# A change to a kernel

A Trainium2 kernel in Tile. Each change is traced through the code before it is run; then its result is given, and at the end why.

## The inputs

From the reference program:

~~~python
D_MODEL = 1024
BATCH = 1
SEQ = 512
DEPTH = 1
DEC_BATCH = 1
DEC_SEQ = 1024
PAST_LEN = 128
D_FF = 2816
MIX_WIDTH = D_MODEL
RG_WIDTH = D_MODEL // 4
RG_HEADS = 4
RG_BW = RG_WIDTH // RG_HEADS
RG_C = 8.0
CONV_W = 4
CONV_LEFT = 2
ATT_HEADS = 4
HEAD_DIM = D_MODEL // 16
ATT_WIDTH = ATT_HEADS * 2 * HEAD_DIM
F_WIDTH = MIX_WIDTH - RG_WIDTH - ATT_WIDTH
F_GROUPS = 4
F_GW = F_WIDTH // F_GROUPS
Q_BLOCK = 128
SPLITS = [RG_WIDTH, 2 * RG_WIDTH, 2 * RG_WIDTH + ATT_WIDTH, 2 * RG_WIDTH + 2 * ATT_WIDTH, 2 * RG_WIDTH + 3 * ATT_WIDTH]
V_OFF = 2 * RG_WIDTH + 2 * ATT_WIDTH
IN_WIDTH = 2 * RG_WIDTH + 3 * ATT_WIDTH + F_WIDTH
ALPHA = (2.0 * DEPTH) ** 0.25
BETA = (8.0 * DEPTH) ** -0.25
LN_EPS = 1e-5
NORM_EPS = 1e-5
kernel_name = 'hymba_rglru_diffattn_fnet_macaron_encoder'
~~~

The reference program's inputs, by name, type and shape:

~~~text
x_prompt: float32 [1, 512, 1024]
x_sample: float32 [1, 1024, 1024]
ln_g: float32 [1, 3, 1024]
ln_b: float32 [1, 3, 1024]
ffn1_wg: float32 [1, 1024, 2816]
ffn1_wu: float32 [1, 1024, 2816]
ffn1_wd: float32 [1, 2816, 1024]
ffn2_wg: float32 [1, 1024, 2816]
ffn2_wu: float32 [1, 1024, 2816]
ffn2_wd: float32 [1, 2816, 1024]
w_in: float32 [1, 1024, 2304]
conv_w: float32 [1, 4, 256]
conv_b: float32 [1, 256]
rg_wa: float32 [1, 2, 4, 64, 64]
rg_ba: float32 [1, 2, 256]
rg_wx: float32 [1, 2, 4, 64, 64]
rg_bx: float32 [1, 2, 256]
rg_lambda: float32 [1, 2, 256]
lambda_qk: float32 [1, 4, 64]
subln_g: float32 [1, 128]
w_out: float32 [1, 1024, 1024]
~~~

## The kernel

This version passes the check below. Parts that the changes do not touch are left out, as marked.

~~~python
import math
from contextlib import ExitStack, contextmanager
from itertools import chain, cycle, islice
import numpy as np
import concourse.bacc as bacc
import concourse.bass as bass
import concourse.tile as tile
from concourse import mybir
from concourse.bass_utils import run_bass_kernel_spmd
from concourse.masks import make_identity
dt = mybir.dt
F32, F32R, F16, BF16 = dt.float32, dt.float32r, dt.float16, dt.bfloat16
AF = mybir.ActivationFunctionType
ALU = mybir.AluOpType
PSUM = bass.MemoryType.PSUM
DRAM = bass.MemoryType.DRAM
P = 128
D = 1024
KD = D // P
FF = 2816
CH = 512
SEQS = (512, 1024)
RG, HEADS, HD = 256, 4, 64
ATT = HEADS * 2 * HD
FW, FGW = 256, 64
ALPHA = 2.0 ** 0.25
EPS = 1e-5
LAM_INIT = 0.8 - 0.6 * math.exp(0.0)
OFF_Q, OFF_K, OFF_V, OFF_F = 2 * RG, 2 * RG + ATT, 2 * RG + 2 * ATT, 2 * RG + 3 * ATT
PASSES = ((0, 0), (0, 1), (1, 0))
DIST0 = 896
NCH, TPC = 3, CH // P
QC = 256
EARLY, LATE = 3, 2
RPACE = lambda n: 2 * n
FIRST = 30
PACE = lambda n: 2 + 2.4 * n + max(0, n - 14) * (0.8 - 2.4)
AHEAD = {(q, h): 2 + ((q, h) == (9, 2)) for q in range(2) for h in range(HEADS)}
RATE = (8, 1)
STORE = lambda nc, t: nc.sync
FN = 256
BATCH = 4
POOLED = lambda t: t % 2 == 0
MIXER = lambda nc, q, qb: nc.vector
LOOK = (2, 3)
CHUNKS = ((0, 0), (1, 0), (1, CH))
SLOTS = {"xt": 6, "w": 5, "x": 6, "p": 2, "a": 5, "b": 2, "d": 2}
TURNS, TURNS_LATE = "axaxapaxaxapx", "apaxaapax"
MIXER_SLOTS = {"r": 2, "m": 4}
FFN_SLOTS = {"t": 6, "h": 5}
MIXER_BANKS = {"big": 3, "mm": 2}
FFN_BANKS = {"up": 4, "big": 2}
ROWS = sum(SEQS) // P
HALF = ROWS // 2
HT = HALF // 2 * P
UNITS = 5
PAIR = 2 * P
NP = FF // PAIR
SEVEN = range(7)
STAGE = 2
PREP = 3
SCRATCH = 2048
SQ_SCALE = 2.0 ** 64
def f32(ap):
    return ap.bitcast(F32)
def run(steps):
    for _ in steps:
        pass
class Steps:
    def __init__(self, *parts):
        self.parts, self.done = chain(*parts), 0
    def __iter__(self):
        return self
    def __next__(self):
        self.done += 1
        return next(self.parts)
def along(steps, others, share):
    for n, _ in enumerate(steps):
        while others.done < int(share(n)):
            next(others, None)
    run(others)
class Kernel:
    def __init__(self, tc, ins, outs):
        self.tc, self.nc, self.ins, self.outs = tc, tc.nc, ins, outs
    def slot(self, tag, shape, dtype=F32):
        if tag == "any":
            tag = next(self.turns)
        elif tag == "any_b":
            tag = next(self.turns_b)
        pool, bufs = (self.shared, SLOTS) if tag in SLOTS else (self.pool, self.slots)
        return pool.tile([P] + shape, dtype, tag=tag, name=tag, bufs=bufs[tag])
    def psum(self, tag, shape):
        return self.ps.tile([P] + shape, F32, tag=tag, name=tag, bufs=self.banks[tag])
    @contextmanager
    def phase(self, name, slots, banks):
        with self.tc.tile_pool(name=name, bufs=1, reuse_waits="tile") as self.pool, \
                self.tc.tile_pool(name=f"{name}_ps", bufs=1, space=PSUM, reuse_waits="tile") as self.ps:
            self.slots, self.banks, self.raw = slots, banks, "r" if "r" in slots else "a"
            yield
    def tiny(self, tag, shape):
        return self.small.tile([P] + shape, F32, tag=tag, name=tag)
    def split(self, hi, lo, src):
        self.nc.scalar.copy(hi, src)
        self.nc.vector.tensor_sub(lo, src, f32(hi))
    def mm3(self, out, lhs, rhs, first, last, onto=False):
        for n, (l, r) in enumerate(PASSES):
            self.nc.tensor.matmul(out, lhs(l), rhs(r), start=first and n == 0, stop=last and n == 2, skip_group_check=onto)
    def weights(self, src):
        _, a, b = src.shape
        raw = self.slot(self.raw, [a, b])
        self.nc.sync.dma_start(raw, src)
        w = self.slot("w", [2, a, b], F32R)
        self.split(w[:, 0], w[:, 1], raw)
        return w
    def transposed(self, xt, col, x):
        ps = self.psum("big", [KD, P])
        for k in range(KD):
            self.nc.tensor.transpose(ps[:, k, :], x[:, k * P:(k + 1) * P], self.ident)
        self.split(xt[0][:, :, col:col + P], xt[1][:, :, col:col + P], ps)
    def load_rows(self, src, tag):
        xs = []
        for row in src:
            x = self.slot(tag, [D])
            self.nc.sync.dma_start(x, row)
            xs.append(x)
        return xs
    def columns(self, rows):
        made = []
        def get():
            if not made:
                made.append([self.slot("xt", [KD, CH], F32R) for _ in range(2)])
                for t, x in enumerate(rows()):
                    self.transposed(made[0], t * P, x)
            return made[0]
        return get
    def columns_to(self, rows, to):
        for t, row in enumerate(rows):
            x, = self.load_rows([row], "p")
            yield
            xt = [self.slot("a", [KD, P], F32R) for _ in range(2)]
            self.transposed(xt, 0, x)
            for l in range(2):
                self.nc.sync.dma_start(f32(to[l])[:, :, t * P:(t + 1) * P], f32(xt[l]))
            yield
    def columns_from(self, src):
        made = []
        def get():
            if not made:
                made.append([self.slot("xt", [KD, CH], F32R) for _ in range(2)])
                for x, l in zip(made[0], src):
                    self.nc.sync.dma_start(f32(x), f32(l))
            return made[0]
        return get
    def ln_params(self, i, tag):
        ps = [self.slot(tag, [D]) for _ in range(2)]
        for p, n in zip(ps, ("ln_g", "ln_b")):
            self.nc.sync.dma_start(p, self.ins[n][0][i:i + 1, :].to_broadcast([P, D]))
        return ps
    def layer_norm(self, rows, sums, params, dst=None, part=range(TPC)):
        nc = self.nc
        for t0 in part[::BATCH]:
            ts = range(t0, min(t0 + BATCH, part.stop))
            n = len(ts)
            st = self.tiny("st", [3, TPC])[:, :, :n]
            mean, var, rs = (st[:, i] for i in range(3))
            if sums.shape[2] > 1:
                nc.vector.tensor_reduce(mean, sums[:, t0:t0 + n], axis=mybir.AxisListType.X, op=ALU.add)
                nc.vector.tensor_scalar(mean, mean, -1.0 / D, None, op0=ALU.mult)
            else:
                nc.vector.tensor_scalar(mean, sums[:, t0:t0 + n, 0], -1.0 / D, None, op0=ALU.mult)
            for t in ts:
                k = t - t0
                nc.scalar.activation(self.slot("b", [D], BF16), rows[t], AF.Square, bias=mean[:, k:k + 1],
                                     accum_out=var[:, k:k + 1])
            nc.vector.tensor_scalar(var, var, 1.0 / D, EPS / ALPHA ** 2, op0=ALU.mult, op1=ALU.add)
            nc.gpsimd.tensor_tensor(rs, var, self.mhalf[:, :n], op=ALU.pow)
            for t in ts:
                a, k = rows[t], t - t0
                nc.vector.scalar_tensor_tensor(a, a, mean[:, k:k + 1], params[0], op0=ALU.add, op1=ALU.mult)
            for t in ts:
                a, k = rows[t], t - t0
                if POOLED(t):
                    nc.scalar.activation(a, a, AF.Identity, scale=rs[:, k:k + 1])
                    nc.gpsimd.tensor_add(a, a, params[1])
                else:
                    nc.vector.scalar_tensor_tensor(a, a, rs[:, k:k + 1], params[1], op0=ALU.mult, op1=ALU.add)
                if dst is not None:
                    STORE(nc, t).dma_start(dst[t], a)
    def seven(self, rows, store, order, add):
        nc = self.nc
        h = KD // 2
        for n, r in order:
            x, y = rows(r)
            xa, xb, ya, yb = x[:, :CH], x[:, CH:], y[:, :CH], y[:, CH:]
            if n == 2:
                add.tensor_tensor(xa, ya, xa, op=ALU.subtract)
            elif n == 3:
                add.tensor_tensor(xa, yb, xa, op=ALU.subtract)
            elif n == 5:
                add.tensor_tensor(ya, yb, ya, op=ALU.subtract)
            elif n == 6:
                add.tensor_tensor(xb, xb, xa, op=ALU.subtract)
            v = (xb, xa, xa, xa, yb, ya, xb)[n]
            ps = self.psum("big", [KD, P])[:, :h]
            for k in range(h):
                nc.tensor.transpose(ps[:, k, :], v[:, k * P:(k + 1) * P], self.ident)
            store(n, r, ps)
            yield
    def operands(self):
        xt = [self.slot("xt", [UNITS, 2, HT], F32R) for _ in range(6)]
        h = KD // 2
        def pieces(n):
            done = 0
            while done < h:
                u = n * h + done
                m = min(h - done, UNITS - u % UNITS)
                yield done, done + m, xt[u // UNITS][:, u % UNITS:u % UNITS + m]
                done += m
        def store(n, r, ps):
            for k0, k1, to in pieces(n):
                to = to[:, :, :, r * P:(r + 1) * P]
                self.split(to[:, :, 0], to[:, :, 1], ps[:, k0:k1])
        def operand(n, k):
            u = n * h + k
            return xt[u // UNITS][:, u % UNITS]
        return pieces, store, operand
    def operands_to(self, rows, scr, order):
        def store(n, r, ps):
            e = self.slot("a", [KD // 2, 2, P], F32R)
            self.split(e[:, :, 0], e[:, :, 1], ps)
            self.nc.sync.dma_start(f32(scr[n])[:, :, :, r * P:(r + 1) * P], f32(e))
        return self.seven(rows, store, order, self.nc.vector)
    def operands_from(self, scr):
        pieces, _, operand = self.operands()
        for n in SEVEN:
            for k0, k1, to in pieces(n):
                self.nc.sync.dma_start(f32(to), f32(scr[n])[:, k0:k1])
        return operand
    def pairs(self, src):
        held = {}
        def get(r):
            if r not in held:
                held.clear()
                held[r] = self.load_rows([src[r], src[r + HALF // 2]], "p")
            return held[r]
        return get
    def ffn(self, n, which, src, dst, scr, first=False, beside=iter(()), staged=iter(()), meanwhile=iter(())):
        nc = self.nc
        h = KD // 2
        wg, wu, wd = (self.ins[f"ffn{n}_{w}"][0] for w in ("wg", "wu", "wd"))
        sums = self.consts.tile([P, 2, HALF, 1], F32, name=f"sums{n}")
        def load(p):
            ws = []
            for w in (wg, wu):
                raw = self.slot("w", [KD, PAIR])
                nc.sync.dma_start(raw, w[:, p * PAIR:(p + 1) * PAIR].rearrange("(k p) f -> p k f", p=P))
                ws.append(raw)
            return ws
        def load_down(p):
            out = []
            for i in range(2):
                f0 = p * PAIR + i * P
                w = self.slot("w", [2, D], F32R)
                for c0 in range(0, D, CH):
                    raw = self.slot("d", [CH])
                    nc.sync.dma_start(raw, wd[f0:f0 + P, c0:c0 + CH])
                    self.split(w[:, 0, c0:c0 + CH], w[:, 1, c0:c0 + CH], raw)
                out.append(w)
            return out
        class Weights:
            def __init__(s, raw, room=None):
                s.room = room or (lambda: self.slot("b", [h, P]))
                s.a11, s.a21 = raw[:, :h, :P], raw[:, :h, P:]
                s.a12, s.a22 = raw[:, h:, :P], raw[:, h:, P:]
            def made(s, k):
                if k == 0:
                    x = s.a12
                elif k == 1:
                    x = s.a11
                elif k == 2:
                    x = s.s1 = s.room()
                    nc.vector.tensor_add(x, s.a21, s.a22)
                elif k == 3:
                    x = s.s2 = s.room()
                    nc.vector.tensor_sub(x, s.s1, s.a11)
                elif k == 4:
                    x = s.s1
                    nc.vector.tensor_sub(x, s.a12, s.s2)
                elif k == 5:
                    x = s.s2
                    nc.vector.tensor_sub(x, s.a11, s.a21)
                else:
                    x = s.a22
                w = self.slot("a", [2, h, P], F32R)
                self.split(w[:, 0], w[:, 1], x)
                return w
        def quarter():
            return self.slot("t", [HT])
        def product(ps, w, k, onto=False):
            for c in range(h):
                x = operand(k, c)
                self.mm3(ps, lambda l: w[:, l, c, :], lambda r: x[:, r], not onto and c == 0, c == h - 1, onto)
        def up(m, w, got, between):
            b = self.psum("up", [CH])[:, :HT]
            product(b, w(), 0)
            yield
            a = self.psum("up", [CH])[:, :HT]
            product(a, w(), 1)
            s = quarter()
            nc.scalar.copy(s, a)
            nc.vector.tensor_add(s, s, b)
            out(m, got, 0, 0, s)
            yield
            c = self.psum("up", [CH])[:, :HT]
            product(c, w(), 2)
            p5 = quarter()
            nc.scalar.copy(p5, c)
            between()
            yield
            product(a, w(), 3, True)
            s = quarter()
            nc.scalar.copy(s, a)
            yield
            product(c, w(), 4, True)
            nc.vector.tensor_add(s, s, c)
            out(m, got, 0, 1, s)
            between()
            yield
            product(a, w(), 5, True)
            nc.scalar.copy(s2 := quarter(), a)
            nc.vector.tensor_add(s2, s2, p5)
            out(m, got, 1, 1, s2)
            between()
            yield
            product(a, w(), 6, True)
            out(m, got, 1, 0, a)
            yield
        def out(m, got, i, j, x):
            if m == 0:
                g = x if (i, j) != (1, 0) else quarter()
                nc.scalar.activation(g, x, AF.Silu)
                got[i, j] = g
            else:
                g = got[i, j]
                nc.vector.tensor_mul(g, g, x)
                ht = self.slot("h", [2, HT], F32R)
                self.split(ht[:, 0], ht[:, 1], g)
                got[i, j] = ht
        def down(got, ws, t, last):
            j, sl = t // 3, slice(t % 3 * P, (t % 3 + 1) * P)
            pd = self.psum("big", [D])
            for dh in range(2):
                cols = slice(dh * CH, (dh + 1) * CH)
                for i in range(2):
                    self.mm3(pd[:, cols], lambda l: got[i, j][:, l, sl], lambda r: ws[i][:, r, cols], i == 0, i == 1)
            acc = {"accum_out": sums[:, half, t, :]} if last else {}
            nc.vector.scalar_tensor_tensor(accs[t], pd, 0.5 / ALPHA, accs[t], op0=ALU.mult, op1=ALU.add, **acc)
        def norm(half, accs, parts):
            params = self.ln_params(which, "p")
            for part in parts:
                self.layer_norm(accs, sums[:, half], params, dst[half * HALF:(half + 1) * HALF], part)
                yield
        def prepared(todo):
            made = []
            def get():
                while todo and len(made) <= PREP:
                    w, k = todo.pop(0)
                    made.append(w.made(k))
                return made.pop(0)
            return get
        ready = iter(())
        if first:
            rows = self.load_rows(src[:HALF], "x")
            raws = load(0)
            _, store, operand = self.operands()
            ready = self.seven(lambda r: rows[r::3], store, [(k, r) for k in SEVEN for r in range(3)], nc.gpsimd)
            run(islice(ready, 6))
        else:
            raws = load(0)
            operand = self.operands_from(scr[0])
        staging = self.operands_to(self.pairs(src[HALF:]), scr[1], [(k, r) for r in range(3) for k in SEVEN])
        norms = accs = None
        for half in range(2):
            tiles = []
            for p in range(NP):
                got = {}
                rooms = [[], []]
                if not p:
                    both = [self.slot("p", [2, h, P]) for _ in raws]
                    rooms = [[iter((b[:, 0], b[:, 1])).__next__] for b in both]
                left = [Weights(r, *room) for r, room in zip(raws, rooms)]
                def between():
                    if tiles:
                        tiles.pop(0)()
                    elif norms:
                        next(norms, None)
                    if STAGE <= p:
                        next(staging, None)
                if p:
                    w = prepared([(x, k) for x in left for k in SEVEN])
                    products = chain(*(up(m, w, got, between) for m in range(2)))
                else:
                    w = prepared([(x, k) for k in SEVEN for x in left])
                    products = chain.from_iterable(zip(up(0, w, got, between), up(1, w, got, between)))
                for i, _ in enumerate(products):
                    if not p and i % 2:
                        run(islice(ready, 3))
                    if i == len(SEVEN) - 1:
                        if p + 1 < NP:
                            raws = load(p + 1)
                        ws = load_down(p)
                while tiles:
                    tiles.pop(0)()
                if p == 0:
                    if norms:
                        run(norms)
                    accs = self.load_rows(src[half * HALF:(half + 1) * HALF], "x")
                next(beside, None)
                order = range(HALF) if p < NP - 1 else (3, 0, 1, 2, 4, 5)
                tiles = [lambda got=got, ws=ws, t=t, last=p == NP - 1: down(got, ws, t, last) for t in order]
            run(staging)
            if half == 0:
                raws = load(0)
                operand = self.operands_from(scr[1])
                for tile in tiles:
                    tile()
                norms = norm(0, accs, [range(0, 3), range(3, 6)])
                staging = staged
            else:
                run(beside)
                norms = norm(1, accs, [range(t, t + 1) for t in order])
                for tile in tiles:
                    next(meanwhile, None)
                    tile()
                    next(norms)
                run(meanwhile)
    def project(self, xts):
        nc = self.nc
        w_in = self.ins["w_in"][0]
        def block(off, out):
            made = []
            def prepare():
                made.append(self.weights(w_in[:, off:off + P].rearrange("(k p) f -> p k f", p=P)))
            def chunk(c):
                xt, w = xts[c](), made[0]
                ps = self.psum("big", [CH])
                for k in range(KD):
                    self.mm3(ps, lambda l: w[:, l, k, :], lambda r: xt[r][:, k, :], k == 0, k == KD - 1)
                q, c0 = CHUNKS[c]
                out(q, slice(c0, c0 + CH), ps)
            return prepare, chunk
        def plain(name, j):
            def out(q, sl, ps):
                e = self.slot("any_b", [CH])
                nc.scalar.copy(e, ps)
                nc.sync.dma_start(self.scr[name, q][j, :, sl], e)
            return out
        def queries_or_keys(h, j):
            sc = HD ** -0.5 * 2.0 ** (2 * (h + 1))
            def out(q, sl, ps):
                e = [self.slot("any_b", [CH], F32R) for _ in range(2)]
                if j == 0:
                    nc.scalar.mul(e[0], ps, sc)
                    nc.vector.scalar_tensor_tensor(e[1], ps, sc, f32(e[0]), op0=ALU.mult, op1=ALU.subtract)
                else:
                    self.split(e[0], e[1], ps)
                for l in range(2):
                    nc.sync.dma_start(f32(self.scr["qk", q, h, j])[l, :, sl], f32(e[l]))
                self.projected.append((h, j, q, sl))
            return out
        def values(j):
            off, made = OFF_V + j * 2 * P, []
            def prepare():
                made.extend(self.weights(w_in[i * CH:(i + 1) * CH, off:off + 2 * P].rearrange("(k p) f -> p k f", p=P))
                            for i in range(2))
            def chunk(c):
                xt = xts[c]()
                q, c0 = CHUNKS[c]
                for t in range(TPC):
                    ps = self.psum("big", [2 * P])
                    for k in range(KD):
                        self.mm3(ps, lambda l: xt[l][:, k, t * P:(t + 1) * P], lambda r: made[k // 4][:, r, k % 4, :],
                                 k == 0, k == KD - 1)
                    e = self.slot("any_b", [2 * P])
                    nc.scalar.copy(e, ps)
                    nc.sync.dma_start(self.scr["v", q][c0 // P + t, :, j * 2 * P:(j + 1) * 2 * P], e)
# ... lines 487 to 491 left out
        for prepare, _ in blocks[:EARLY]:
# ... lines 493 to 501 left out
        for prepare, chunk in blocks[EARLY:-LATE]:
# ... lines 503 to 506 left out
        for prepare, _ in blocks[-LATE:]:
# ... lines 508 to 512 left out
    def rglru_consts(self):
        nc, ins, c = self.nc, self.ins, self.consts
        self.cw = c.tile([P, 4, 2], F32, name="cw")
        self.cb = c.tile([P, 2], F32, name="cb")
        self.ba = c.tile([P, 2, 2, 2], F32, name="ba")
        v = c.tile([P, 6, 4], F32, name="softplus")
        lam = v[:, 5].rearrange("p (a b) -> p a b", a=2)
        for cb in range(2):
            s = slice(cb * P, (cb + 1) * P)
            nc.sync.dma_start(self.cw[:, :, cb], ins["conv_w"][0][:, s].rearrange("j p -> p j"))
            nc.sync.dma_start(self.cb[:, cb:cb + 1], ins["conv_b"][0][s, None])
            for g, n in enumerate(("rg_ba", "rg_bx")):
                nc.sync.dma_start(self.ba[:, :, g, cb], ins[n][0][:, s].rearrange("d p -> p d"))
            nc.sync.dma_start(lam[:, :, cb], ins["rg_lambda"][0][:, s].rearrange("d p -> p d"))
        l4, z, e, s2, poly = v[:, 5], v[:, 0], v[:, 1], v[:, 2], v[:, 3]
        nc.vector.tensor_scalar(z, l4, -1.0, None, op0=ALU.mult)
        nc.vector.tensor_tensor(e, z, l4, op=ALU.min)
        nc.scalar.activation(e, e, AF.Exp)
        nc.vector.tensor_scalar_add(s2, e, 2.0)
        nc.vector.reciprocal(s2, s2)
        nc.vector.tensor_mul(e, e, s2)
        nc.vector.tensor_mul(s2, e, e)
        nc.vector.memset(poly, 1.0 / 17)
        for k in range(15, 0, -2):
            nc.vector.tensor_mul(poly, poly, s2)
            nc.vector.tensor_scalar_add(poly, poly, 1.0 / k)
        nc.vector.tensor_mul(poly, poly, e)
        nc.vector.tensor_scalar(z, z, 0.0, None, op0=ALU.max)
        nc.vector.scalar_tensor_tensor(z, poly, 2.0, z, op0=ALU.mult, op1=ALU.add)
        self.cl = c.tile([P, 2, 2, 2], F32, name="cl")
        for j in range(2):
            nc.vector.tensor_scalar(self.cl[:, j].rearrange("p a b -> p (a b)"), z, (-8.0, 8.0)[j], None, op0=ALU.mult)
# ... lines 545 to 547 left out
        raw = self.slot("r", [2, 2, 2, P])
# ... lines 549 to 611 left out
    def attention_consts(self):
# ... lines 613 to 617 left out
        self.lam = c.tile([P, 4], F32, name="lam")
# ... lines 619 to 625 left out
    def distances(self):
        nc = self.nc
        t, d = (self.slot("m", [DIST0 + SEQS[1]], F16) for _ in range(2))
        nc.gpsimd.iota(t, pattern=[[-1, DIST0 + SEQS[1]]], base=DIST0, channel_multiplier=1, allow_small_or_imprecise_dtypes=True)
        nc.vector.scalar_tensor_tensor(d, t, -1.0, t, op0=ALU.mult, op1=ALU.min)
        return d
    def attention(self, blocks, dist, others):
        nc = self.nc
        JQ = QC // P
        def ready(q, h):
            if q == 1 and h > 0:
                return (1, KD - 1, 0) in self.mixed
            return len(self.projected) >= (2 * NCH * (h + 1) if q == 0 and h < HEADS - 1 else 2 * NCH * (HEADS - 1) + 2)
        def load(q, h):
            while not ready(q, h):
                next(others)
            S = SEQS[q]
            if S > CH:
                qv, kd = self.slot("xt", [4, S], F32R), self.slot("xt", [2, 2, S], F32R)
                qs, vv = qv[:, 0:2], f32(qv[:, 2]).rearrange("p (b e) -> p b e", e=P)
            else:
                qs, kd, vv = self.slot("any", [2, S], F32R), self.slot("w", [2, 2, S], F32R), self.slot("any", [S // P, P])
            packs[q, h] = qs, kd, vv
            for i in range(2):
                s = slice(i * HD, (i + 1) * HD)
                nc.sync.dma_start(f32(qs[s]), f32(self.scr["qk", q, h, 0])[i].rearrange("(c p) s -> p c s", p=HD))
                yield
                for hl in range(2):
                    nc.sync.dma_start(f32(kd[s, hl]), f32(self.scr["qk", q, h, 1])[hl].rearrange("(c p) s -> p c s", p=HD))
                    yield
            nc.sync.dma_start(vv, self.scr["v", q][:, :, h * P:(h + 1) * P].rearrange("t p e -> p t e"))
        packs, chunks, pairs = {}, {}, []
        def scores(q, h, qb):
            S = SEQS[q]
# ... lines 660 to 706 left out
        def values(q, h, qc):
            NB = SEQS[q] // P
# ... lines 709 to 738 left out
        ahead, tails = [], []
# ... lines 740 to 757 left out
    def fnet(self, q, S):
        nc = self.nc
        H, N = S // 2, FN
# ... lines 761 to 777 left out
        ahead = folded(0)
# ... lines 779 to 796 left out
        parts = fourier_parts(S)
        order = [t for tiles, _, _ in parts for t in tiles]
        tabs = []
        def table():
            if order:
                tabs.append(self.slot("r", [2, 2, N], F32R))
                nc.sync.dma_start(f32(tabs[-1]), f32(self.scr["dft", q])[order.pop(0)])
        table()
        for tiles, sl, mirror in parts:
# ... lines 806 to 829 left out
        for cb in range(2):
            for l in range(2):
                nc.sync.dma_start(f32(self.scr["y", q, 6 + cb])[l], f32(ys[cb][l]))
            for c0 in range(0, S, CH):
                self.mixed[q, 6 + cb, c0] = 1
    def out_proj(self, c, src, accs, beside=None):
        nc = self.nc
        w_out = self.ins["w_out"][0]
        q, c0 = CHUNKS[c]
# ... lines 839 to 855 left out
        for dq in range(4):
# ... lines 857 to 872 left out
    def run(self):
        tc, nc, ins = self.tc, self.nc, self.ins
        with ExitStack() as ctx:
            self.consts = c = ctx.enter_context(tc.tile_pool(name="consts", bufs=1))
            self.small = ctx.enter_context(tc.tile_pool(name="small", bufs=4))
            dram = ctx.enter_context(tc.tile_pool(name="dram", bufs=1, space=DRAM))
            self.shared = ctx.enter_context(tc.tile_pool(name="shared", bufs=1))
            self.ident = c.tile([P, P], F32, name="ident")
            make_identity(nc, self.ident)
            self.turns_b = cycle("bd")
            self.mhalf = c.tile([P, 4], F32, name="mhalf")
            nc.vector.memset(self.mhalf, -0.5)
            self.ones = c.tile([P, 1], F32, name="ones")
            nc.vector.memset(self.ones, 1.0)
            self.sums = c.tile([P, NCH, TPC, 4], F32, name="sums")
            self.scr, self.projected, self.mixed = {}, [], {}
            for q, S in enumerate(SEQS):
                for n in ("rx", "rg", "f"):
                    self.scr[n, q] = dram.tile([2, P, S], F32, name=f"{n}_{q}")
                for h in range(HEADS):
                    for j in range(2):
                        self.scr["qk", q, h, j] = dram.tile([2, P, S], F32R, name=f"qk{q}{h}{j}")
                self.scr["v", q] = dram.tile([S // P, P, ATT], F32, name=f"v_{q}")
                for e in range(KD):
                    self.scr["y", q, e] = dram.tile([2, P, S], F32R, name=f"y{q}{e}")
                self.scr["dft", q] = dram.tile(list(ins[f"dft{q}"].shape), F32R, name=f"dft_{q}")
                self.scr["chan", q] = dram.tile(list(ins["chan"].shape[1:]), F32R, name=f"chan_{q}")
            x1 = [dram.tile([P, D], F32, name=f"x1_{i}") for i in range(ROWS)]
            x2 = [dram.tile([P, D], F32, name=f"x2_{i}") for i in range(ROWS)]
            x1p = [dram.tile([P, D], F32, name=f"x1p_{i}") for i in range(TPC)]
            xs = [x[0][t * P:(t + 1) * P, :] for x, S in zip((ins["x_prompt"], ins["x_sample"]), SEQS) for t in range(S // P)]
            outs = [o[0][t * P:(t + 1) * P, :] for o, S in zip(self.outs, SEQS) for t in range(S // P)]
            chunk = lambda rows, c: rows[c * TPC:(c + 1) * TPC]
            def tables():
                yield
                pieces = [(self.scr["chan", q].rearrange("a p n -> p a n"), ins["chan"][q].rearrange("a p n -> p a n"))
                          for q in range(2)]
                pieces += [(self.scr["dft", q][t, :, cs], ins[f"dft{q}"][t, :, cs])
                           for q in range(2) for t in range(ins[f"dft{q}"].shape[0]) for cs in range(2)]
                for n, (to, table) in enumerate(pieces):
                    b = self.slot("b", [2, FN], F32R)
                    nc.gpsimd.dma_start(b, table)
                    nc.sync.dma_start(f32(to), f32(b))
                    if n % 2:
                        yield
            scr = [[[dram.tile([P, KD // 2, 2, HT], F32R, name=f"ops{n}{i}{k}") for k in SEVEN] for i in range(2)] for n in range(2)]
            cols = [dram.tile([P, KD, CH], F32R, name=f"cols{l}") for l in range(2)]
            xts = [self.columns_from(cols)] + [self.columns(lambda c=c: self.load_rows(chunk(x1, c), "x")) for c in range(1, NCH)]
            project = self.project(xts)
            def begun():
                xts[0]()
                yield
                for _ in islice(project, EARLY):
                    yield
            with self.phase("ffn1", FFN_SLOTS, FFN_BANKS):
                self.ffn(1, 0, xs, x1, scr[0], True, tables(), self.columns_to(chunk(x1, 0), cols), begun())
            with self.phase("mixer", MIXER_SLOTS, MIXER_BANKS):
                self.mixer(project, x1, x2, x1p, chunk, scr[1][0])
            with self.phase("ffn2", FFN_SLOTS, FFN_BANKS):
                self.ffn(2, 2, x2, outs, scr[1])
    def mixer(self, project, x1, x2, x1p, chunk, scr):
        self.turns = cycle(TURNS)
        self.rglru_consts()
        self.attention_consts()
        gw = self.rglru_gates()
        recurrent = Steps(*(self.rglru(q, S, gw) for q, S in enumerate(SEQS)))
        run(islice(project, 10))
        dist = self.distances()
        along(islice(project, FIRST - 10), recurrent, RPACE)
        blocks = [[(q, h, b) for h in range(HEADS) for b in range(S // P)] for q, S in enumerate(SEQS)]
        accs = [[] for _ in range(NCH)]
        def norm(c, rows):
            params = self.ln_params(1, "x")
            self.layer_norm(rows, self.sums[:, c], params, chunk(x2, c))
        def first_norm():
            norm(0, self.load_rows(x1p, "x"))
            yield
        order = [(k, r) for r in range(3) for k in SEVEN]
        staging = self.operands_to(self.pairs(x2[:HALF]), scr, order)
        others = Steps(project, self.fnet(0, SEQS[0]), self.fnet(1, SEQS[1]),
                       self.out_proj(0, chunk(x1, 0), None, beside=x1p), first_norm(),
                       self.out_proj(1, chunk(x1, 1), accs[1]))
        along(self.attention(blocks[0] + blocks[1], dist, others), others, PACE)
        norm(1, accs[1])
        run(islice(staging, len(SEVEN)))
        for _ in self.out_proj(2, chunk(x1, 2), accs[2]):
            next(staging, None)
        run(staging)
        norm(2, accs[2])
def _r12(x):
    b = np.asarray(x, np.float32).view(np.uint32).astype(np.uint64)
    b = (b + 0x7FF + ((b >> 12) & 1)) & 0xFFFFF000
    return b.astype(np.uint32).view(np.float32)
def _hi_lo(x):
    hi = _r12(x.astype(np.float32))
    return np.stack([hi, _r12(x - hi)])
def fourier_parts(S):
    if S == 2 * FN:
        return [((0, 1), slice(0, S, 2), None), ((2, 3), slice(1, S, 2), None)]
    assert S == 4 * FN
    return [((0, 1), slice(0, S, 4), None), ((2, 3), slice(2, S, 4), None),
            ((4, 5, 6, 7), slice(1, S // 2, 2), slice(S - 1, S // 2, -2))]
# ... lines 975 to 979 left out
        for tiles, sl, _ in fourier_parts(S):
# ... lines 981 to 993 left out
def kernel(**inputs):
    nc = bacc.Bacc("TRN2", target_bir_lowering=False, num_devices=1, dynamic_dma_scratch_size=SCRATCH)
    arrays, ins = {}, {}
    for name, a in {**inputs, **_tables()}.items():
        a = np.ascontiguousarray(a)
        arrays[f"in_{name}"] = a
        ins[name] = nc.dram_tensor(f"in_{name}", a.shape, dt.from_np(a.dtype), kind="ExternalInput").ap()
    outs = [nc.dram_tensor(f"out_{i}", (1, S, D), F32, kind="ExternalOutput").ap() for i, S in enumerate(SEQS)]
    with tile.TileContext(nc) as tc:
        Kernel(tc, ins, outs).run()
    r = run_bass_kernel_spmd(nc, [arrays], core_ids=[0])
    return tuple(r.results[0][f"out_{i}"] for i in range(2))
~~~

## The check

Each version is built for the chip and then run in the instruction-level simulator with its race detector on. The run must end, and the outputs must be finite and agree with the reference within bounds. A version can fail by a data race, a semaphore race, a deadlock, NaN or inf, wrong values, a read of memory that it has not written, or a refusal by the build. The simulator fills memory that was never written with NaN and refuses most reads of bytes that still belong to an earlier tile. Tile gives a tile its slot at its first write; tiles of one tag take their slots in the order in which the code first writes them, while other ready work may be reordered; a deadlock over slots is found when the kernel is built.

## Change 1, to the kernel above

~~~diff
--- before.py
+++ after.py
@@ -48,8 +48,10 @@
 TURNS, TURNS_LATE = "axaxapaxaxapx", "apaxaapax"
 MIXER_SLOTS = {"r": 2, "m": 4}
 FFN_SLOTS = {"t": 6, "h": 5}
+LATE_SLOTS = {"t": 10, "h": 3}
 MIXER_BANKS = {"big": 3, "mm": 2}
 FFN_BANKS = {"up": 4, "big": 2}
+LATE_BANKS = {"up": 4, "big": 4}
 ROWS = sum(SEQS) // P
 HALF = ROWS // 2
 HT = HALF // 2 * P
@@ -59,6 +61,8 @@
 SEVEN = range(7)
 STAGE = 2
 PREP = 3
+STREAM = 2
+DOWN_AT = (0, 1, 3, 4, 6, 8, 9, 11)
 SCRATCH = 2048
 SQ_SCALE = 2.0 ** 64
 def f32(ap):
@@ -138,7 +142,11 @@
             x, = self.load_rows([row], "p")
             yield
             xt = [self.slot("a", [KD, P], F32R) for _ in range(2)]
-            self.transposed(xt, 0, x)
+            for k0 in range(0, KD, KD // 2):
+                ps = self.psum("big", [KD // 2, P])
+                for k in range(KD // 2):
+                    self.nc.tensor.transpose(ps[:, k, :], x[:, (k0 + k) * P:(k0 + k + 1) * P], self.ident)
+                self.split(xt[0][:, k0:k0 + KD // 2], xt[1][:, k0:k0 + KD // 2], ps)
             for l in range(2):
                 self.nc.sync.dma_start(f32(to[l])[:, :, t * P:(t + 1) * P], f32(xt[l]))
             yield
@@ -170,7 +178,7 @@
                 nc.vector.tensor_scalar(mean, sums[:, t0:t0 + n, 0], -1.0 / D, None, op0=ALU.mult)
             for t in ts:
                 k = t - t0
-                nc.scalar.activation(self.slot("b", [D], BF16), rows[t], AF.Square, bias=mean[:, k:k + 1],
+                nc.scalar.activation(self.slot("a", [D], BF16), rows[t], AF.Square, bias=mean[:, k:k + 1],
                                      accum_out=var[:, k:k + 1])
             nc.vector.tensor_scalar(var, var, 1.0 / D, EPS / ALPHA ** 2, op0=ALU.mult, op1=ALU.add)
             nc.gpsimd.tensor_tensor(rs, var, self.mhalf[:, :n], op=ALU.pow)
@@ -244,11 +252,12 @@
                 held[r] = self.load_rows([src[r], src[r + HALF // 2]], "p")
             return held[r]
         return get
-    def ffn(self, n, which, src, dst, scr, first=False, beside=iter(()), staged=iter(()), meanwhile=iter(())):
+    def ffn(self, n, which, src, dst, scr, wscr, first=False, beside=iter(()), staged=iter(()), meanwhile=iter(())):
         nc = self.nc
         h = KD // 2
         wg, wu, wd = (self.ins[f"ffn{n}_{w}"][0] for w in ("wg", "wu", "wd"))
-        sums = self.consts.tile([P, 2, HALF, 1], F32, name=f"sums{n}")
+        sums = self.consts.tile([P, 2, HALF, 2], F32, name=f"sums{n}")
+        scale = 0.5 / ALPHA
         def load(p):
             ws = []
             for w in (wg, wu):
@@ -256,17 +265,21 @@
                 nc.sync.dma_start(raw, w[:, p * PAIR:(p + 1) * PAIR].rearrange("(k p) f -> p k f", p=P))
                 ws.append(raw)
             return ws
-        def load_down(p):
+        def load_down(p, tag="d", n=CH):
             out = []
             for i in range(2):
                 f0 = p * PAIR + i * P
                 w = self.slot("w", [2, D], F32R)
-                for c0 in range(0, D, CH):
-                    raw = self.slot("d", [CH])
-                    nc.sync.dma_start(raw, wd[f0:f0 + P, c0:c0 + CH])
-                    self.split(w[:, 0, c0:c0 + CH], w[:, 1, c0:c0 + CH], raw)
+                for c0 in range(0, D, n):
+                    raw = self.slot(tag, [n])
+                    nc.sync.dma_start(raw, wd[f0:f0 + P, c0:c0 + n])
+                    self.split(w[:, 0, c0:c0 + n], w[:, 1, c0:c0 + n], raw)
                 out.append(w)
             return out
+        def load_both(p):
+            raw = self.slot("w", [2, D])
+            nc.sync.dma_start(raw, wd[p * PAIR:(p + 1) * PAIR, :].rearrange("(j q) d -> q j d", q=P))
+            return raw
         class Weights:
             def __init__(s, raw, room=None):
                 s.room = room or (lambda: self.slot("b", [h, P]))
@@ -300,7 +313,7 @@
             for c in range(h):
                 x = operand(k, c)
                 self.mm3(ps, lambda l: w[:, l, c, :], lambda r: x[:, r], not onto and c == 0, c == h - 1, onto)
-        def up(m, w, got, between):
+        def up(m, w, got, between, result, fifth=quarter):
             b = self.psum("up", [CH])[:, :HT]
             product(b, w(), 0)
             yield
@@ -309,11 +322,11 @@
             s = quarter()
             nc.scalar.copy(s, a)
             nc.vector.tensor_add(s, s, b)
-            out(m, got, 0, 0, s)
+            out(m, got, 0, 0, s, result)
             yield
             c = self.psum("up", [CH])[:, :HT]
             product(c, w(), 2)
-            p5 = quarter()
+            p5 = fifth()
             nc.scalar.copy(p5, c)
             between()
             yield
@@ -323,19 +336,19 @@
             yield
             product(c, w(), 4, True)
             nc.vector.tensor_add(s, s, c)
-            out(m, got, 0, 1, s)
+            out(m, got, 0, 1, s, result)
             between()
             yield
             product(a, w(), 5, True)
             nc.scalar.copy(s2 := quarter(), a)
             nc.vector.tensor_add(s2, s2, p5)
-            out(m, got, 1, 1, s2)
+            out(m, got, 1, 1, s2, result)
             between()
             yield
             product(a, w(), 6, True)
-            out(m, got, 1, 0, a)
-            yield
-        def out(m, got, i, j, x):
+            out(m, got, 1, 0, a, result)
+            yield
+        def out(m, got, i, j, x, result):
             if m == 0:
                 g = x if (i, j) != (1, 0) else quarter()
                 nc.scalar.activation(g, x, AF.Silu)
@@ -343,65 +356,132 @@
             else:
                 g = got[i, j]
                 nc.vector.tensor_mul(g, g, x)
-                ht = self.slot("h", [2, HT], F32R)
-                self.split(ht[:, 0], ht[:, 1], g)
-                got[i, j] = ht
+                if result:
+                    got[i, j] = self.slot(result, [2, HT], F32R)
+                    self.split(got[i, j][:, 0], got[i, j][:, 1], g)
         def down(got, ws, t, last):
             j, sl = t // 3, slice(t % 3 * P, (t % 3 + 1) * P)
-            pd = self.psum("big", [D])
-            for dh in range(2):
-                cols = slice(dh * CH, (dh + 1) * CH)
-                for i in range(2):
-                    self.mm3(pd[:, cols], lambda l: got[i, j][:, l, sl], lambda r: ws[i][:, r, cols], i == 0, i == 1)
-            acc = {"accum_out": sums[:, half, t, :]} if last else {}
-            nc.vector.scalar_tensor_tensor(accs[t], pd, 0.5 / ALPHA, accs[t], op0=ALU.mult, op1=ALU.add, **acc)
+            parts = 2 if half else 1
+            for dq in range(parts):
+                n = D // parts
+                at = slice(dq * n, (dq + 1) * n)
+                pd = self.psum("big", [n])
+                for c0 in range(0, n, CH):
+                    cols = slice(dq * n + c0, dq * n + c0 + CH)
+                    for i in range(2):
+                        self.mm3(pd[:, c0:c0 + CH], lambda l: got[i, j][:, l, sl], lambda r: ws[i][:, r, cols], i == 0, i == 1)
+                acc = {"accum_out": sums[:, half, t, dq:dq + 1]} if last else {}
+                nc.vector.scalar_tensor_tensor(accs[t][:, at], pd, scale, accs[t][:, at], op0=ALU.mult, op1=ALU.add, **acc)
+        def down_seven(got, raw):
+            a11, a12, a21, a22 = (got[j, i] for i in range(2) for j in range(2))
+            b11, b12, b21, b22 = (raw[:, j, l * CH:(l + 1) * CH] for j in range(2) for l in range(2))
+            made, banks = [], {}
+            def less(to, x, y):
+                nc.vector.tensor_sub(to, x, y)
+                return to
+            def operands(k):
+                if k == 2:
+                    nc.vector.tensor_add(s1, a21, a22)
+                    x, y = s1, less(t1, b12, b11)
+                elif k == 4:
+                    less(s2, s1, a11)
+                    x, y = less(s1, a12, s2), b22
+                elif k == 0:
+                    x, y = a12, b21
+                elif k == 1:
+                    x, y = a11, b11
+                elif k == 3:
+                    x, y = s2, less(t1, b22, t1)
+                elif k == 5:
+                    x, y = less(a21, a11, a21), less(b12, b22, b12)
+                else:
+                    x, y = a22, less(b21, b21, t1)
+                l, r = self.slot("h", [2, HT], F32R), self.slot("a", [2, CH], F32R)
+                self.split(l[:, 0], l[:, 1], x)
+                self.split(r[:, 0], r[:, 1], y)
+                made.append((l, r))
+            order = (2, 4, 0, 1, 3, 5, 6)
+            s1, s2 = (self.slot("b", [HT]) for _ in range(2))
+            t1 = self.slot("d", [CH])
+            operands(order[0])
+            yield
+            for n, k in enumerate(order):
+                if n + 1 < len(order):
+                    operands(order[n + 1])
+                l, r = made.pop(0)
+                chain_, i, d = {2: ("c", 1, 1), 4: ("c", 0, 1), 0: ("b", 0, 0), 1: ("a", 0, 0), 3: ("a", 0, 1), 5: ("a", 1, 1),
+                                6: ("a", 1, 0)}[k]
+                for t in range(3):
+                    onto = (chain_, t) in banks
+                    if not onto:
+                        banks[chain_, t] = self.psum("big", [CH])
+                    ps = banks[chain_, t]
+                    self.mm3(ps, lambda q: l[:, q, t * P:(t + 1) * P], lambda q: r[:, q], not onto, True, onto)
+                    x = accs[i * 3 + t][:, d * CH:(d + 1) * CH]
+                    nc.vector.scalar_tensor_tensor(x, ps, scale, x, op0=ALU.mult, op1=ALU.add)
+                yield
         def norm(half, accs, parts):
             params = self.ln_params(which, "p")
             for part in parts:
-                self.layer_norm(accs, sums[:, half], params, dst[half * HALF:(half + 1) * HALF], part)
-                yield
-        def prepared(todo):
+                self.layer_norm(accs, sums[:, half] if half else sums[:, half, :, :1], params, dst[half * HALF:(half + 1) * HALF], part)
+                yield
+        def prepared(todo, keep):
             made = []
             def get():
                 while todo and len(made) <= PREP:
-                    w, k = todo.pop(0)
+                    w, k, m = todo.pop(0)
                     made.append(w.made(k))
+                    if keep is not None:
+                        nc.sync.dma_start(f32(keep)[:, m * len(SEVEN) + k], f32(made[-1]))
                 return made.pop(0)
             return get
+        def kept(todo):
+            slots, views = [], []
+            def ahead(n=STREAM):
+                while todo and len(slots) < n:
+                    w = self.slot("w", [2, 2, h, P], F32R)
+                    nc.sync.dma_start(f32(w), f32(todo.pop(0)))
+                    slots.append(w)
+            def get():
+                if not views:
+                    ahead(1)
+                    w = slots.pop(0)
+                    views.extend(w[:, i] for i in range(2))
+                    ahead()
+                return views.pop(0)
+            return get, ahead
+        def first_pair(raws, tags):
+            rooms = [iter([self.slot(t, [h, P]) for t in tags]) for _ in raws]
+            left = [Weights(r, room.__next__) for r, room in zip(raws, rooms)]
+            return prepared([(x, k, m) for k in SEVEN for m, x in enumerate(left)], None)
         ready = iter(())
         if first:
             rows = self.load_rows(src[:HALF], "x")
             raws = load(0)
             _, store, operand = self.operands()
             ready = self.seven(lambda r: rows[r::3], store, [(k, r) for k in SEVEN for r in range(3)], nc.gpsimd)
-            run(islice(ready, 6))
         else:
             raws = load(0)
             operand = self.operands_from(scr[0])
+        both = lambda w, got, result: chain.from_iterable(zip(*(up(m, w, got, between, result) for m in range(2))))
+        last = (3, 0, 1, 2, 4, 5)
+        half, tiles = 0, []
         staging = self.operands_to(self.pairs(src[HALF:]), scr[1], [(k, r) for r in range(3) for k in SEVEN])
-        norms = accs = None
-        for half in range(2):
-            tiles = []
+        def between():
+            if tiles:
+                tiles.pop(0)()
+            if STAGE <= p:
+                next(staging, None)
+        with self.phase(f"ffn{n}a", FFN_SLOTS, FFN_BANKS):
+            run(islice(ready, 6))
             for p in range(NP):
                 got = {}
-                rooms = [[], []]
-                if not p:
-                    both = [self.slot("p", [2, h, P]) for _ in raws]
-                    rooms = [[iter((b[:, 0], b[:, 1])).__next__] for b in both]
-                left = [Weights(r, *room) for r, room in zip(raws, rooms)]
-                def between():
-                    if tiles:
-                        tiles.pop(0)()
-                    elif norms:
-                        next(norms, None)
-                    if STAGE <= p:
-                        next(staging, None)
                 if p:
-                    w = prepared([(x, k) for x in left for k in SEVEN])
-                    products = chain(*(up(m, w, got, between) for m in range(2)))
+                    left = [Weights(r) for r in raws]
+                    w = prepared([(x, k, m) for m, x in enumerate(left) for k in SEVEN], wscr[p])
+                    products = chain(*(up(m, w, got, between, "h") for m in range(2)))
                 else:
-                    w = prepared([(x, k) for k in SEVEN for x in left])
-                    products = chain.from_iterable(zip(up(0, w, got, between), up(1, w, got, between)))
+                    products = both(first_pair(raws, "pp"), got, "h")
                 for i, _ in enumerate(products):
                     if not p and i % 2:
                         run(islice(ready, 3))
@@ -409,31 +489,59 @@
                         if p + 1 < NP:
                             raws = load(p + 1)
                         ws = load_down(p)
-                while tiles:
-                    tiles.pop(0)()
+                run(tile() for tile in tiles)
                 if p == 0:
-                    if norms:
-                        run(norms)
-                    accs = self.load_rows(src[half * HALF:(half + 1) * HALF], "x")
+                    accs = self.load_rows(src[:HALF], "x")
                 next(beside, None)
-                order = range(HALF) if p < NP - 1 else (3, 0, 1, 2, 4, 5)
-                tiles = [lambda got=got, ws=ws, t=t, last=p == NP - 1: down(got, ws, t, last) for t in order]
+                order = range(HALF) if p < NP - 1 else last
+                tiles = [lambda got=got, ws=ws, t=t, end=p == NP - 1: down(got, ws, t, end) for t in order]
             run(staging)
-            if half == 0:
-                raws = load(0)
-                operand = self.operands_from(scr[1])
-                for tile in tiles:
-                    tile()
-                norms = norm(0, accs, [range(0, 3), range(3, 6)])
-                staging = staged
-            else:
-                run(beside)
-                norms = norm(1, accs, [range(t, t + 1) for t in order])
-                for tile in tiles:
-                    next(meanwhile, None)
-                    tile()
-                    next(norms)
-                run(meanwhile)
+            raws = load(0)
+            operand = self.operands_from(scr[1])
+            run(tile() for tile in tiles)
+        half, staging = 1, staged
+        norms = norm(0, accs, [range(0, 3), range(3, 6)])
+        get, ahead = kept([wscr[p][:, c:c + 2] for p in range(1, NP) for c in range(0, 2 * len(SEVEN), 2)])
+        def between():
+            if p == 0:
+                next(norms, None)
+            if STAGE <= p:
+                next(staging, None)
+        with self.phase(f"ffn{n}b", LATE_SLOTS, LATE_BANKS):
+            steps = iter(())
+            for p in range(NP):
+                got = {}
+                result = "a" if p == NP - 1 else None
+                if p:
+                    fifth = lambda: self.slot("d", [HT])
+                    products = chain(*(up(m, get, got, between, result, fifth) for m in range(2)))
+                else:
+                    products = both(first_pair(raws, "bd"), got, result)
+                for i, _ in enumerate(products):
+                    if i in DOWN_AT:
+                        next(steps, None)
+                    if i == 8:
+                        if p < NP - 1:
+                            raw = load_both(p)
+                        else:
+                            ws = load_down(p, "p", D)
+                        if p == 0:
+                            ahead()
+                run(steps)
+                if p == 0:
+                    run(norms)
+                    accs = self.load_rows(src[HALF:], "x")
+                next(beside, None)
+                if p < NP - 1:
+                    steps = down_seven(got, raw)
+            run(staging)
+            run(beside)
+            norms = norm(1, accs, [range(t, t + 1) for t in last])
+            for t in last:
+                next(meanwhile, None)
+                down(got, ws, t, True)
+                next(norms)
+            run(meanwhile)
     def project(self, xts):
         nc = self.nc
         w_in = self.ins["w_in"][0]
@@ -924,12 +1032,11 @@
                 yield
                 for _ in islice(project, EARLY):
                     yield
-            with self.phase("ffn1", FFN_SLOTS, FFN_BANKS):
-                self.ffn(1, 0, xs, x1, scr[0], True, tables(), self.columns_to(chunk(x1, 0), cols), begun())
+            wscr = [dram.tile([P, 2 * len(SEVEN), 2, KD // 2, P], F32R, name=f"left{p}") for p in range(NP)]
+            self.ffn(1, 0, xs, x1, scr[0], wscr, True, tables(), self.columns_to(chunk(x1, 0), cols), begun())
             with self.phase("mixer", MIXER_SLOTS, MIXER_BANKS):
                 self.mixer(project, x1, x2, x1p, chunk, scr[1][0])
-            with self.phase("ffn2", FFN_SLOTS, FFN_BANKS):
-                self.ffn(2, 2, x2, outs, scr[1])
+            self.ffn(2, 2, x2, outs, scr[1], wscr)
     def mixer(self, project, x1, x2, x1p, chunk, scr):
         self.turns = cycle(TURNS)
         self.rglru_consts()
~~~

### Trace

1. The diff, hunk by hunk.
   - Constants: `LATE_SLOTS` (t 10, h 3), `LATE_BANKS` (up 4, big 4), `STREAM`, `DOWN_AT`.
   - `columns_to`: two "big" tiles of `[KD // 2, P]` replace one of `[KD, P]`.
   - `layer_norm`: the Square discard moves from tag "b" to tag "a".
   - `ffn`: takes `wscr`; `sums` gets a last dimension of 2; `load_down` gets a tag and a width; `load_both` is new, on tag "w".
   - `up`, `out`: a `result` tag and a `fifth` allocator.
   - `down`: two halves of 512 columns when `half` is 1. `down_seven` is new, using tags h, a, b, d and "big".
   - `prepared` writes to `wscr`; `kept` reads it back through "w"; `first_pair` replaces the `both` buffers.
   - The half loop becomes two phases, each with its own pools.
   - `run`: `wscr` DRAM tiles, and `ffn` calls without an outer phase.

2. PSUM space. Phase a has up 4 × one bank, plus big 2 × `[D]` (4 KiB, two banks), which is 8 banks. In phase b, "big" users are `[n]` with n = 512, `[CH]`, the new `columns_to` tile of 4·128 = 512 floats, and whatever `begun()` reaches in `project`, whose printed prepare uses no PSUM. `seven` asks for `[KD, P]`, but `run(staging)` finishes it inside phase a. So 4 + 4 = 8 banks, which is the whole of PSUM.

3. SBUF growth. FFN_SLOTS: 6·1536 + 5·3072 = 24576 bytes. LATE_SLOTS: 10·1536 + 3·3072 = 24576 bytes. The "w" tile `[2, 2, h, P]` is 8 KiB, as is the existing `[2, 8, 128]`. `sums` adds 48 bytes per call. Growth is negligible.

4. Does `down_seven` compute the right product? `got[j, i]` gives a11 = got[0,0], a12 = got[1,0], a21 = got[0,1], a22 = got[1,1]; rows are the second index and contraction the first, matching `down`. Chain c adds M2 to (1,1), then M2+M4 to (0,1). Chain b adds M0 to (0,0). Chain a adds M1 to (0,0), M1+M3 to (0,1), M1+M3+M5 to (1,1) and M1+M3+M5+M6 to (1,0). These are the seven-product sums, with t1 = b12−b11, then b22−t1, and at the last k b21−t1 written into b21. In-place updates come after the reads that need old values: `less(a21, a11, a21)` follows s1, and b12 changes only at k = 5.

5. Does accumulating onto a bank that has been read lose bits? The Trainium skill's PSUM page says only TensorE instructions change the written bits, and that a synchronised read of a partial sum is allowed. Each chain tile is a bank of its own, so no other start clears it. At most 3 chain tiles are carried from one k to the next, against 4 slots.

6. Who writes `wscr` before `kept` reads it? With p ≥ 1 in phase a, `prepared` stores slice `m * 7 + k` for every m and k, 14 slices. `kept` reads pairs 0–1, 2–3, up to 12–13, for p from 1, in the order m then k. p = 0 is never stored and never read. These are Tile-tracked DRAM tiles, so the reads follow the writes.

7. Tag "a" in phase b, 5 slots. At the last p, four `got` results are held there until `down`. The last `down_seven` step falls at i = 11, when got[0,0] and got[0,1] are held besides one r. In the tail, four are held and the discard or a `weights` raw uses the fifth briefly. At p = 0, `made` holds 3 when `between` takes a discard, so one can be freed. This closes by count.

8. `first_pair` in phase a, called as `first_pair(raws, "pp")`. The line is `rooms = [iter([self.slot(t, [h, P]) for t in tags]) for _ in raws]`. `raws` has two entries (gate and up) and `tags` has two characters, so four tiles of tag "p" are made. `SLOTS` gives "p" 2 slots. The replaced code made two tiles of `[2, h, P]`, one per raw, each holding both temporaries in its halves; two tiles fitted two slots. Do the four new tiles need to be live at once?

9. The writes, in the order of `[(x, k, m) for k in SEVEN for m, x in enumerate(left)]`:
   - k = 2, m = 0: `x = s.s1 = s.room()`, first write of p-tile A (gate s1), which takes slot 0.
   - k = 2, m = 1: p-tile B (up s1) takes slot 1. The tile order of first writes is A, B, then the s2 tiles.
   - k = 3, m = 0: `x = s.s2 = s.room()`, then `nc.vector.tensor_sub(x, s.s1, s.a11)`: first write of a third "p" tile, C.
   - k = 4, m = 0: `x = s.s1`, then `nc.vector.tensor_sub(x, s.a12, s.s2)` writes A again and reads C; the following split reads A.

10. Can C get a slot? A is released only after its k = 4 split, and that subtraction needs C's contents. B is released only after the k = 4, m = 1 work, which needs the fourth tile D, which comes behind C in the tag's order. Both slots are therefore held by tiles whose last uses depend on C or D. C waits for A or B, and A and B wait for C and D. Could the smaller shape help? No: a `[h, P]` tile is 2 KiB but still takes one slot of its tag, and slots are not shared between live tiles.

11. Does any schedule avoid it? A's rewrite at k = 4 reads `s.s2` by data dependence, so no reordering frees A before C is written. Could the gate weights run to the end before the up weights start? B is first written before C in code, so it occupies the second slot. Other "p" users cannot help; `staging` starts only at `STAGE <= p` and adds no slots. The stop falls at p = 0 of the first `ffn` call, before any new stage of phase b.

12. The same helper in phase b uses "bd": each raw takes one b and one d, so 2 of each against 2 slots each. That count closes, so the contradiction is special to "pp".

13. Forecast: the arithmetic, the PSUM chains, the scratch traffic and the "a" counts close. The certain fault is four simultaneously live "p" tiles over two slots, with a closed wait cycle independent of the schedule. It should be reported as a slot deadlock while the kernel is built, ahead of any numerical result.

Verdict before the run: it deadlocks (chance of passing: 4 in 100).

### Result

The version deadlocked.

~~~text
DeadlockException: Deadlock detected!
Tile p_267 (needed by I-364, InstTensorTensor from kernel.py::298) is waiting for a slot of tag 'p' (without tag= or offset=, a tile's tag is its name) of pool 'shared' (bufs=2); all of that tag's slots are held by p_266, p_268.
Tile b_879 (needed by I-880, InstTensorTensor from kernel.py::295) is waiting for a slot of tag 'b' (without tag= or offset=, a tile's tag is its name) of pool 'shared' (bufs=2); all of that tag's slots are held by b_715, b_721.
Tile d_904 (needed by I-905, InstDMACopy from kernel.py::275) is waiting for a slot of tag 'd' (without tag= or offset=, a tile's tag is its name) of pool 'shared' (bufs=2); all of that tag's slots are held by d_526, d_530.
Tile w_525 (needed by I-528, InstTensorCopy from kernel.py::107) is waiting for a slot of tag 'w' (without tag= or offset=, a tile's tag is its name) of pool 'shared' (bufs=5); all of that tag's slots are held by w_202, w_204, w_512, w_514, w_516.
Tile big_865 (needed by I-866, InstMatmult from kernel.py::111) is waiting for a slot of tag 'big' (without tag= or offset=, a tile's tag is its name) of pool 'ffn1a_ps' (bufs=2); all of that tag's slots are held by big_781, big_831.
Tile x_5308 (needed by I-5309, InstDMACopy from kernel.py::128) is waiting for a slot of tag 'x' (without tag= or offset=, a tile's tag is its name) of pool 'shared' (bufs=6); all of that tag's slots are held by x_694, x_696, x_698, x_700, x_702, x_704.
If the tiles on a line above must be live at the same time, raise bufs= for their tag or give some of them another tag.
  line 1109, in kernel: with tile.TileContext(nc) as tc:
~~~

## Trying a fix

Steps 8 to 11 found this: p_267, needed by the InstTensorTensor at line 298, is the gate's second temporary, and p_266 and p_268 hold both slots (bufs=2). The repair must supply four temporaries within two "p" tiles, as two halves each.

~~~diff
--- before.py
+++ after.py
@@ -452,5 +452,6 @@
             return get, ahead
         def first_pair(raws, tags):
-            rooms = [iter([self.slot(t, [h, P]) for t in tags]) for _ in raws]
+            n = 2 // len(tags)
+            rooms = [iter([s[:, i] for s in [self.slot(t, [n, h, P]) for t in tags] for i in range(n)]) for _ in raws]
             left = [Weights(r, room.__next__) for r, room in zip(raws, rooms)]
             return prepared([(x, k, m) for k in SEVEN for m, x in enumerate(left)], None)
@@ -482,5 +483,5 @@
                     products = chain(*(up(m, w, got, between, "h") for m in range(2)))
                 else:
-                    products = both(first_pair(raws, "pp"), got, "h")
+                    products = both(first_pair(raws, "p"), got, "h")
                 for i, _ in enumerate(products):
                     if not p and i % 2:
~~~

Phase a now writes one `[2, h, P]` tile of "p" per raw, 4 KiB like `[D]`, so two tiles meet two slots. Phase b keeps one "b" and one "d" tile of 2 KiB per temporary. No space is added. The remaining risk is a second fault that this stop hid: "w" reaches exactly five with `ahead()`, "t" reaches ten, and "d" holds `t1` beside one `p5`. These counts close, which favours a pass. Chance of passing: 77 in 100.

The patched version passed the check.

The run confirms that two halved "p" tiles cure the fault; it was not run on a chip. Nothing of the change is given up. The counts in the forecast are not proven singly. Phase b keeps one "b" and one "d" tile per raw, one tile for each temporary, and not one of both "per temporary". "`t` reaches ten" is false: at i = 8 eight tiles are needed, three old, four current and one temporary. At the last pair six "w" tiles are wanted, so one waits. The halves are not the only repair: `first_pair(raws, "bp")` in phase a would ask for two "b" and two "p" tiles against two slots each, and was not tried.

## Why change 1 failed

The deciding rule is that each live tile of a tag holds one slot, whatever its shape. It comes from the code's `bufs=bufs[tag]` and from the message. Before the change each raw had one `[2, h, P]` tile whose halves served as s1 and s2, so two tiles met two slots. The "bd" call needs no cure.

On a chip. The build stops while the instructions are being ordered, so no program exists and nothing reaches a chip.

The trace in hindsight. Steps 8 to 11 decided it. The patched version passed, so phase b, which the first stop had kept from being tested, meets no fault in the check. Step 12's count for "bd" is borne out with it.

To carry over. When scratch that was two halves of one tile becomes separate tiles of the same tag, count the tiles live together against that tag's `bufs`, following the order in which they are first written and last read.
